# A change to a kernel

A Trainium2 kernel in Tile. Each change is traced through the code before it is run; then its result is given, and at the end why.

## The inputs

From the reference program:

~~~python
D_MODEL = 2048
BATCH = 1
SEQ = 256
DEPTH = 2
N_MIXERS = 3
HEAD_DIM = 64
ROPE_DIM = HEAD_DIM // 4
ROPE_THETA = 500000.0
NORM_EPS = 1e-5
A_HEADS = D_MODEL // HEAD_DIM
A_KV_HEADS = A_HEADS // 8
A_GROUP = A_HEADS // A_KV_HEADS
A_WIDTH = A_HEADS * HEAD_DIM
A_KV_WIDTH = A_KV_HEADS * HEAD_DIM
A_IN = 2 * A_WIDTH + 2 * A_KV_WIDTH
A_WINDOW = 128
A_QBLOCK = 128
B_HEADS = D_MODEL // HEAD_DIM
B_KV_GROUPS = 4
B_GROUP = B_HEADS // B_KV_GROUPS
B_WIDTH = B_HEADS * HEAD_DIM
B_KV_WIDTH = B_KV_GROUPS * HEAD_DIM
B_N_BRANCH = 3
B_IN = 2 * B_WIDTH + 6 * B_KV_WIDTH + B_N_BRANCH * B_HEADS
CMP_BLOCK = 32
CMP_STRIDE = 16
CMP_HIDDEN = 4 * HEAD_DIM
SLC_BLOCK = 64
SLC_TOPK = 16
B_WINDOW = 512
B_QBLOCK = 64
WIN_QBLOCK = 128
C_WIDTH = D_MODEL
C_IN = 4 * C_WIDTH
CONV_WIDTH = 3
N_A = (DEPTH + 2) // N_MIXERS
N_B = (DEPTH + 1) // N_MIXERS
N_C = DEPTH // N_MIXERS
kernel_name = "hybrid_swa_nsa_shortconv_trunk"
~~~

The reference program's inputs, by name, type and shape:

~~~text
x: float32 [1, 256, 2048]
positions: int32 [1, 256]
norm_w: float32 [2, 2048]
final_norm_w: float32 [2048]
a_w_in: float32 [1, 2048, 4608]
a_sinks: float32 [1, 32]
a_w_out: float32 [1, 2048, 2048]
b_w_in: float32 [1, 2048, 5728]
b_cmp_k_pos: float32 [1, 32, 64]
b_cmp_k_w1: float32 [1, 2048, 256]
b_cmp_k_w2: float32 [1, 256, 64]
b_cmp_v_pos: float32 [1, 32, 64]
b_cmp_v_w1: float32 [1, 2048, 256]
b_cmp_v_w2: float32 [1, 256, 64]
b_w_out: float32 [1, 2048, 2048]
c_w_in: float32 [0, 2048, 8192]
c_conv_w: float32 [0, 3, 2048]
c_w_out: float32 [0, 2048, 2048]
~~~

## The kernel

This version passes the check below. Parts that the changes do not touch are left out, as marked.

~~~python
import math
from collections import deque
from contextlib import ExitStack
import numpy as np
import concourse.bass as bass
import concourse.tile as tile
from concourse import mybir
from concourse._compat import with_exitstack
F32 = mybir.dt.float32
F32R = mybir.dt.float32r
I32 = mybir.dt.int32
AF = mybir.ActivationFunctionType
OP = mybir.AluOpType
AX = mybir.AxisListType
P = 128
D = 2048
KT = D // P
NT = 2
S = NT * P
NG = 4
HPG = 8
HD = 64
NB = 512
EPS = 1e-5
NEG = -3.0e38
FLOOR = -1.0e38
NC_CMP = 15
CH = 256
KEYS_B = 2 * S + 16
INV_FREQ = [1.0, 0.1939227432012558, 0.03760603070259094, 0.007292664609849453,
            0.0014142135623842478, 0.00027424818836152554, 5.3182957344688475e-05,
            1.0313385246263351e-05]
MAGIC = 12582912.0
TWO_PI = (6.28125, 0.0019350051879882812, 3.019916050561733e-07)
@with_exitstack
def trunk(ctx: ExitStack, tc: tile.TileContext, x, positions, norm_w, final_norm_w,
          a_w_in, a_sinks, a_w_out, b_w_in, kc_pos, kc_w1, kc_w2, vc_pos, vc_w1, vc_w2,
          b_w_out, consts, out):
    nc = tc.nc
    PE, ACT, DVE, POOL, SP = nc.tensor, nc.scalar, nc.vector, nc.gpsimd, nc.sync
    sb = ctx.enter_context(tc.tile_pool(name="sb", bufs=1))
    pp = ctx.enter_context(tc.tile_pool(name="pp", bufs=1, space=bass.MemoryType.PSUM))
    def acc_bank(name):
        return pp.tile([P, NB], F32, tag="acc", name=name, bufs=3)
    def s_bank(name):
        return pp.tile([P, NB], F32, tag="s", name=name, bufs=2)
    def t_bank(name, dt=F32):
        return pp.tile([P, 4, P], dt, tag="t", name=name, bufs=2)
    def dram(ap, off, pattern):
        return bass.AP(tensor=ap.tensor, offset=ap.offset + off, ap=pattern)
    def copy(out, in_, scale=1.0):
        ACT.activation(out, in_, AF.Copy, scale=scale)
    pos_i = sb.tile([P, NT], I32, name="pos_i")
    POOL.dma_start(pos_i, dram(positions, 0, [[1, P], [P, NT]]))
    cst = sb.tile([P, P + 8], F32, name="cst")
    SP.dma_start(cst, dram(consts, 0, [[CW, P], [1, P + 8]]))
    ident = cst[:, 0:P]
    xt = [sb.tile([P, D], F32, name=f"x{t}") for t in range(NT)]
    for h in range(2):
        for t in range(NT):
            SP.dma_start(xt[t][:, h * 1024:(h + 1) * 1024],
                         dram(x, t * P * D + h * 1024, [[D, P], [1, 1024]]))
        if h == 0:
            nw = sb.tile([32, 512], F32, tag="q32", name="nw", bufs=2)[:, 0:P]
            SP.dma_start(nw, dram(norm_w, 0, [[P, 32], [1, P]]))
    sinks = sb.tile([P, 32], F32, name="sinks")
    POOL.dma_start(sinks, dram(a_sinks, 0, [[0, P], [1, 32]]))
    identr = sb.tile([P, P], F32R, name="identr")
    DVE.tensor_copy(identr, ident)
    nhalf = sb.tile([P, 1], F32, name="nhalf")
    DVE.memset(nhalf, -0.5)
    posf = sb.tile([P, NT], F32, name="posf")
    DVE.tensor_copy(posf, pos_i)
    ang = sb.tile([P, NT, 8], F32, name="ang")
    for t in range(NT):
        DVE.tensor_scalar(ang[:, t], cst[:, P:P + 8], posf[:, t:t + 1], None, op0=OP.mult)
    red = sb.tile([P, 2, NT, 8], F32, name="red")
    rnd = sb.tile([P, 2, NT, 8], F32, name="rnd")
    for i, shift in enumerate((0.0, 0.25)):
        DVE.tensor_scalar(rnd[:, i], ang, 1.0 / (2.0 * math.pi), shift, op0=OP.mult, op1=OP.add)
        DVE.tensor_scalar(rnd[:, i], rnd[:, i], MAGIC, None, op0=OP.add)
        DVE.tensor_scalar(rnd[:, i], rnd[:, i], -MAGIC, None, op0=OP.add)
        src = ang
        for c in TWO_PI:
            DVE.scalar_tensor_tensor(red[:, i], rnd[:, i], -c, src, op0=OP.mult, op1=OP.add)
            src = red[:, i]
        if i:
            DVE.tensor_scalar(red[:, i], red[:, i], math.pi / 2, None, op0=OP.add)
    lim = float(np.nextafter(np.float32(math.pi), np.float32(0)))
    DVE.tensor_scalar(red, red, lim, -lim, op0=OP.min, op1=OP.max)
    cs = sb.tile([P, NT, 2, 8], F32, name="cs")
    sn = sb.tile([P, NT, 2, 8], F32, name="sn")
# ... lines 93 to 96 left out
    mask = sb.tile([P, 4, P], F32, name="mask")
    mask_c = sb.tile([P, NT, 16], F32, name="mask_c")
    for m in (mask, mask_c):
        POOL.memset(m, 0.0)
    for m in (mask[:, 0], mask[:, 2]):
        POOL.affine_select(out=m, in_=m, pattern=[[-1, P]], compare_op=OP.is_ge, fill=NEG,
                           base=0, channel_multiplier=1)
    POOL.affine_select(out=mask[:, 3], in_=mask[:, 3], pattern=[[1, P]], compare_op=OP.is_ge,
                       fill=NEG, base=-1, channel_multiplier=-1)
    for t in range(NT):
        POOL.affine_select(out=mask_c[:, t], in_=mask_c[:, t], pattern=[[-16, 16]],
                           compare_op=OP.is_ge, fill=NEG, base=P * t - 31, channel_multiplier=1)
    mflat = mask.rearrange("p a b -> p (a b)")
    nsink = sb.tile([P, 32], F32, name="nsink")
    DVE.tensor_scalar(nsink, sinks, -1.0, None, op0=OP.mult)
    gT = sb.tile([P, 32], F32, name="gT")
    tb = t_bank("nwT")
    PE.transpose(tb[:, 0, 0:32], nw, ident[0:32, 0:32])
    copy(gT, tb[:, 0, 0:32])
    urgent, queue = deque(), deque()
    state = {"credit": 0.0, "rate": 0.0}
    flags = set()
    def run_one():
        if urgent:
# ... lines 121 to 132 left out
    def background():
        state["credit"] = min(state["credit"] + state["rate"], 2 * state["rate"] + 200)
        while state["credit"] > 0:
            c = run_one()
            if c is None:
                state["credit"] = min(state["credit"], 0.0)
                return
            state["credit"] -= c
    def need(flag):
        while flag not in flags:
            c = run_one()
            assert c is not None, flag
    def new_hT():
        return (sb.tile([P, KT, S], F32R, tag="hT_hi", name="hT_hi"),
                sb.tile([P, KT, S], F32R, tag="hT_lo", name="hT_lo"))
    ssq = [sb.tile([P, NT, 4], F32, name=f"ssq{i}") for i in range(3)]
    rms = [sb.tile([P, NT], F32, name=f"r{i}") for i in range(3)]
    rq = [sb.tile([P, NT], F32, name=f"rq{i}") for i in range(2)]
    rh = [sb.tile([P, NT], F32, name=f"rh{i}") for i in range(2)]
    rbc = sb.tile([P, S], F32, name="rbc")
    def square(i, t, j):
        junk = sb.tile([P, NB], F32, tag="q32", name="junk", bufs=2)
        ACT.activation(junk, xt[t][:, j * NB:(j + 1) * NB], AF.Square, accum_out=ssq[i][:, t, j:j + 1])
    def rstd(i):
        ms = sb.tile([P, NT], F32, tag="ms", name="ms", bufs=2)
        DVE.tensor_reduce(ms, ssq[i], AX.X, OP.add)
        DVE.tensor_scalar(ms, ms, 1.0 / D, EPS, op0=OP.mult, op1=OP.add)
        POOL.tensor_tensor(out=rms[i], in0=ms, in1=nhalf.to_broadcast([P, NT]), op=OP.pow)
    def scales(i):
        rstd(i)
        DVE.tensor_scalar(rq[i], rms[i], HD ** -0.5, None, op0=OP.mult)
        DVE.tensor_scalar(rh[i], rms[i], 0.5, None, op0=OP.mult)
    def scale_rows(i):
        tb = t_bank("rbc")
        for t in range(NT):
            PE.transpose(tb[:, t, :], rh[i][:, t:t + 1].to_broadcast([P, P]), ident)
        copy(rbc, tb[:, 0:2, :].rearrange("p a b -> p (a b)"))
    def hT_col(i, hT, t, j):
        tb = t_bank("xT")
        for k in range(4):
            kt = 4 * j + k
            PE.transpose(tb[:, k, :], xt[t][:, kt * P:(kt + 1) * P], ident)
        for k in range(4):
            kt = 4 * j + k
            g = gT[:, i * KT + kt:i * KT + kt + 1]
            hi = hT[0][:, kt, t * P:(t + 1) * P]
            copy(hi, tb[:, k, :], scale=g)
            DVE.scalar_tensor_tensor(hT[1][:, kt, t * P:(t + 1) * P], tb[:, k, :], g, hi.bitcast(F32),
                                     op0=OP.mult, op1=OP.subtract)
    steps = []
    class Step:
        pass
    def load(st):
        raw = sb.tile([P, 1024], F32, tag="raw", name="raw", bufs=4)
        st.raw = raw
        st.dma(raw)
    def split(st):
        n = st.cols
        st.hi = sb.tile([P, 1024], F32R, tag="w_hi", name="w_hi", bufs=3)
        st.lo = sb.tile([P, 1024], F32R, tag="w_lo", name="w_lo", bufs=3)
        copy(st.hi[:, 0:n], st.raw[:, 0:n])
        DVE.tensor_sub(st.lo[:, 0:n], st.raw[:, 0:n], st.hi[:, 0:n])
    def w_dma(w, row0, nk, col0, ncol, width):
        def dma(raw):
            SP.dma_start(raw[:, 0:nk * ncol].rearrange("p (k n) -> p k n", k=nk),
                         dram(w, row0 * width + col0, [[width, P], [P * width, nk], [1, ncol]]))
        return dma
    def add_steps(w, width, col0, kind, act, post, before=None):
        blk = {}
        def mk(i):
            st = Step()
            st.cols = 1024
            st.dma = w_dma(w, i * 2 * P, 2, col0, NB, width)
            def half(b):
                if before:
                    before(i)
                hT = act()
                if i == 0:
                    blk[b] = acc_bank(f"acc{b}")
                ps = blk[b]
                for kk in range(2):
                    kt = 2 * i + kk
                    wh, wl = (w_[:, kk * NB:(kk + 1) * NB] for w_ in (st.hi, st.lo))
                    for pi, (ai, w_) in enumerate(((0, wh), (0, wl), (1, wh))):
                        first = kt == 0 and pi == 0
                        last = kt == KT - 1 and pi == 2
                        if kind == "tok":
                            PE.matmul(ps, hT[ai][:, kt, b * P:(b + 1) * P], w_, start=first, stop=last)
                        else:
                            for f in range(2):
                                fc = (2 * b + f) * P
                                PE.matmul(ps[:, f * S:(f + 1) * S], w_[:, fc:fc + P], hT[ai][:, kt, :],
                                          start=first and f == 0, stop=last, skip_group_check=True)
                if i == KT // 2 - 1:
                    post(b, ps)
            st.halves = [lambda: half(0), lambda: half(1)]
            return st
        for i in range(KT // 2):
            steps.append(mk(i))
    def rope(v, t, nh):
        tmp = sb.tile([P, 2, HPG, 16], F32, tag="rope", name="rope")
        a, b = tmp[:, 0, 0:nh, :], tmp[:, 1, 0:nh, :]
        def bc(tab, lo, n):
            return tab[:, t].rearrange("p a b -> p (a b)")[:, None, lo:lo + n].to_broadcast([P, nh, n])
        POOL.tensor_tensor(out=a, in0=v[:, :, 0:16], in1=bc(cs, 0, 16), op=OP.mult)
        POOL.tensor_tensor(out=b[:, :, 0:8], in0=v[:, :, 8:16], in1=bc(sn, 0, 8), op=OP.mult)
        POOL.tensor_tensor(out=b[:, :, 8:16], in0=v[:, :, 0:8], in1=bc(sn, 8, 8), op=OP.mult)
        POOL.tensor_tensor(out=v[:, :, 0:16], in0=a, in1=b, op=OP.add)
    qs = {}
    def post_q(layer, g):
        def post(t, ps):
            q32 = sb.tile([P, HPG, HD], F32, tag="q32", name="q32", bufs=2)
            copy(q32.rearrange("p h d -> p (h d)"), ps, scale=rq[layer][:, t:t + 1])
            rope(q32, t, HPG)
            s = sb.tile([P, HPG, 2, HD], F32R, tag="qs", name="qs", bufs=2)
            copy(s[:, :, 0, :], q32)
            DVE.tensor_sub(s[:, :, 1, :], q32, s[:, :, 0, :])
            qs[layer, g, t] = s
            flags.add(("q", layer, g, t))
        return post
    def q_transposed(layer, g, t):
        s = qs.pop((layer, g, t))
        qT = sb.tile([P, HPG, P], F32R, tag="qT", name="qT", bufs=2)
        for h in range(2):
            tb = t_bank("qT", F32R)
            for i in range(4):
                PE.transpose(tb[:, i, :], s[:, 4 * h + i].rearrange("p a d -> p (a d)"), identr)
            copy(qT[:, 4 * h:4 * h + 4, :], tb.bitcast(F32))
            yield 230.0
        return qT
    def key_stack(k32, n, name):
        s = sb.tile([P, 2, NG, 2, HD], F32R, tag="qs", name=name, bufs=2)
        src = k32[0:n, :, None, :].to_broadcast([n, NG, 2, HD])
        copy(s[0:n, 0], src)
        DVE.tensor_sub(s[0:n, 1], src, s[0:n, 0])
        return s
    def keys_to(kT, s, off):
        for hl in range(2):
            tb = t_bank("kT", F32R)
            for g in range(NG):
                PE.transpose(tb[:, g, :], s[:, hl, g].rearrange("p a d -> p (a d)"), identr)
            copy(kT[:, :, hl, off:off + P], tb.bitcast(F32))
            yield 230.0
    def post_kv(layer, kT, offs, vt):
        def post(t, ps):
            k32 = sb.tile([P, HPG, HD], F32, tag="q32", name="k32", bufs=2)[:, 0:NG]
            copy(k32.rearrange("p h d -> p (h d)"), ps[:, 0:256], scale=rms[layer][:, t:t + 1])
            DVE.tensor_scalar(vt()[:, t, :], ps[:, 256:512], rms[layer][:, t:t + 1], None, op0=OP.mult)
            rope(k32, t, NG)
            s = key_stack(k32, P, "kstack")
            urgent.append(keys_to(kT(), s, offs[t]))
        return post
    us = {}
    def post_z(layer, g):
        def post(b, ps):
            if b == 0:
                us[layer, g] = sb.tile([P, 4, S], F32, tag="u", name="u", bufs=2)
            u = us[layer, g][:, 2 * b:2 * b + 2, :]
            DVE.tensor_tensor(u, ps.rearrange("p (a b) -> p a b", a=2),
                              rbc[:, None, :].to_broadcast([P, 2, S]), op=OP.mult)
            th = sb.tile([P, 2, S], F32, tag="q32", name="th", bufs=2)
            ACT.activation(th, u, AF.Tanh)
            DVE.scalar_tensor_tensor(u, th, 1.0, u, op0=OP.add, op1=OP.mult)
            if b == 1:
                flags.add(("z", layer, g))
        return post
    def new_aT():
        return (sb.tile([P, KT, S], F32R, tag="aT_hi", name="aT_hi"),
                sb.tile([P, KT, S], F32R, tag="aT_lo", name="aT_lo"))
    def finalize(layer, g, t, pv, aT):
        while ("z", layer, g) not in flags:
            yield None
        u = us[layer, g][:, :, t * P:(t + 1) * P]
        DVE.tensor_tensor(u, u, pv, op=OP.mult)
        hi = aT[0][:, 4 * g:4 * g + 4, t * P:(t + 1) * P]
        copy(hi, u)
        DVE.tensor_sub(aT[1][:, 4 * g:4 * g + 4, t * P:(t + 1) * P], u, hi)
        flags.add(("a", layer, g, t))
        yield 0.0
    def evac(i, out, in_):
        if i % 2:
            DVE.tensor_copy(out, in_)
        else:
            copy(out, in_)
    def pt_tile():
        return sb.tile([P, 4, P], F32, tag="pt", name="pt", bufs=4)
    def pv_pair(pv, v, pts, first, last):
        for par in range(2):
            PE.matmul(pv[par * HD:(par + 1) * HD], v, pts[par], start=first, stop=last)
    def a_scores(g, t, kT, qT, par, sm, nm, den):
# ... lines 323 to 340 left out
        es = sb.tile([P, 4], F32, tag="es", name="es", bufs=2)
# ... lines 342 to 344 left out
        DVE.tensor_tensor(den, den, es, op=OP.add)
        DVE.reciprocal(den, den)
        POOL.tensor_tensor(out=sm[0][:, :, 0:n], in0=sm[0][:, :, 0:n],
                           in1=den[:, :, None].to_broadcast([P, 4, n]), op=OP.mult)
        yield 0.0
    def p_transposed(sms, br, off, k):
        pts = []
        for par in range(2):
            tb = t_bank("pT")
            for i in range(4):
                PE.transpose(tb[:, i, :], sms[par][br][:, i, off:off + P], ident)
            pt = pt_tile()
            evac(par + k, pt, tb)
            pts.append(pt)
            yield 440.0
        return pts
    def sm_tile():
        return sb.tile([P, 4, S], F32, tag="sm", name="sm", bufs=4)
    def pv_blocks(sms, blocks, pv, close):
        prev = None
        for k, (br, off, v) in enumerate(blocks):
            pts = yield from p_transposed(sms, br, off, k)
            if prev:
                pv_pair(pv, *prev, prev_first, False)
                yield 900.0
            prev, prev_first = (v, pts), k == 0
        pv_pair(pv, *prev, prev_first, close)
        yield 900.0
    def zip_pieces(a, b):
        live = [x_ for x_ in (a, b) if x_ is not None]
        while live:
            for x_ in list(live):
                try:
                    yield next(x_)
                except StopIteration:
                    live.remove(x_)
    def pv_bank():
        return pp.tile([P, 4, P], F32, tag="pv", name="pv", bufs=1)
    def a_front(g, t, kT, box):
        while ("q", 0, g, t) not in flags:
            yield None
        qT = yield from q_transposed(0, g, t)
        sms = []
        for par in range(2):
            sm = [sm_tile()]
            nm = sb.tile([P, 4], F32, tag="nm", name="nm", bufs=4)
            den = sb.tile([P, 4], F32, tag="den", name="den", bufs=4)
            yield from a_scores(g, t, kT, qT, par, sm, nm, den)
            sms.append(sm)
        box.append(sms)
    def a_back(g, t, vt, sms, aT):
        pv = pv_bank()
        gs = slice(g * HD, (g + 1) * HD)
        yield from pv_blocks(sms, [(0, i * P, vt[:, t - i, gs]) for i in range(t + 1)], pv, True)
        yield from finalize(0, g, t, pv, aT)
    def pipeline(units, front, back):
        prev = None
        for u in units + [None]:
            box = []
            fr = front(*u, box) if u else None
            bk = back(*prev[0], prev[1]) if prev else None
            yield from zip_pieces(fr, bk)
            prev = (u, box[0]) if u else None
    A_IN = a_w_in.shape[2]
    hT0 = new_hT()
    kTA = sb.tile([P, NG, 2, KEYS_B], F32R, tag="kT", name="kTA")
    vA = sb.tile([P, NT, NG * HD], F32, tag="va", name="vA")
    aTA = new_aT()
    def first_block(i):
        if i not in first_done:
            first_done.add(i)
            j = i // 2 + 1
            if j < 4:
                hT_col(0, hT0, i % 2, j)
            for t, jj in {0: [(0, 0), (0, 1)], 1: [(1, 0), (1, 1)], 2: [(0, 2), (0, 3)], 3: [(1, 2), (1, 3)]}.get(i, []):
                square(0, t, jj)
            if i == 4:
                scales(0)
            if i == 5:
                scale_rows(0)
    first_done = set()
    add_steps(a_w_in[0], A_IN, 2048, "tok", lambda: hT0,
              post_kv(0, lambda: kTA, (P, 0), lambda: vA), before=first_block)
    for g in range(NG):
        add_steps(a_w_in[0], A_IN, g * NB, "tok", lambda: hT0, post_q(0, g))
        add_steps(a_w_in[0], A_IN, 2560 + g * NB, "feat", lambda: hT0, post_z(0, g))
    nA = len(steps)
    hT1 = []
    def out_before(layer):
        def before(i):
            for t in range(NT):
                need(("a", layer, i // 2, t))
        return before
    def hT_gen(j):
        for t in range(NT):
            hT_col(1, hT1[0], t, j)
            yield 440.0
        flags.add(("hT", j))
        if j == 3:
            scales(1)
            yield 0.0
            scale_rows(1)
            yield 220.0
    def post_out_a(j):
        def post(t, ps):
            cols = slice(j * NB, (j + 1) * NB)
            DVE.tensor_tensor(xt[t][:, cols], ps, xt[t][:, cols], op=OP.add)
            square(1, t, j)
            if t == NT - 1:
                if not hT1:
                    hT1.append(new_hT())
                urgent.append(hT_gen(j))
        return post
    for j in range(4):
        add_steps(a_w_out[0], D, j * NB, "tok", lambda: aTA, post_out_a(j),
                  before=out_before(0) if j == 0 else None)
    nA_out = len(steps)
    B_IN = b_w_in.shape[2]
    hT_b = lambda: hT1[0]
    lay = {}
    def b_tiles():
        lay["kT"] = sb.tile([P, NG, 2, KEYS_B], F32R, tag="kT", name="kTB")
        lay["vs"] = sb.tile([P, NT, NG * HD], F32, tag="va", name="vs")
        lay["vw"] = sb.tile([P, NT, NG * HD], F32, tag="vw", name="vw")
        lay["kc"] = [room(NG * P).rearrange("p (g u) -> p g u", g=NG) for _ in range(2)]
        lay["vbd"] = sb.tile([P, NG, P], F32R, tag="vbd", name="vbd")
        lay["gate"] = sb.tile([P, NT, 3, 32], F32, tag="gate", name="gate")
        DVE.memset(lay["kT"][:, :, :, 271:272].bitcast(F32), 0.0)
        DVE.memset(lay["vbd"].bitcast(F32), 0.0)
    def kc_gen(t, s):
        for kind in range(2):
            tb = t_bank("kcT")
            for g in range(NG):
                PE.transpose(tb[:, g, :], s[:, kind * NG + g].rearrange("p a d -> p (a d)"), ident)
            for par in range(2):
                rows = slice(par * HD, (par + 1) * HD)
                evac(par, lay["kc"][kind][rows, :, t * HD:(t + 1) * HD], tb[rows, :, par::2])
            yield 440.0
        if t == NT - 1:
            for kind in range(2):
                yield from mlp_inputs(kind)
    def post_kc(t, ps):
        if t == 0:
            b_tiles()
        s = sb.tile([P, 2 * NG, 2, HD], F32, tag="qs", name="kcdup", bufs=2)
        DVE.tensor_scalar(s, ps.rearrange("p (a d) -> p a d", d=HD)[:, :, None, :].to_broadcast([P, 2 * NG, 2, HD]),
                          rms[1][:, t:t + 1], None, op0=OP.mult)
        urgent.append(kc_gen(t, s))
    mlp = {}
    POS = {0: kc_pos, 1: vc_pos}
    W1 = {0: kc_w1, 1: vc_w1}
    W2 = {0: kc_w2, 1: vc_w2}
    def room(n, rows=P):
        o = mlp["used"]
        mlp["used"] += n
        return mlp["room"][0:rows, o:o + n]
    def mlp_loads():
        mlp["X"] = sb.tile([P, KT * S], F32R, tag="aT_hi", name="X")
        mlp["room"] = sb.tile([P, KT * S], F32, tag="aT_lo", name="room")
        mlp["used"] = 0
        for kind in range(2):
            mlp["pos", kind] = room(P, KT)
            POOL.dma_start(mlp["pos", kind], dram(POS[kind], 0, [[P, KT], [1, P]]))
            mlp["w2", kind] = room(2 * HD).rearrange("p (a d) -> p a d", a=2)
            POOL.dma_start(mlp["w2", kind], dram(W2[kind], 0, [[HD, P], [P * HD, 2], [1, HD]]))
        mlp["fold"] = room(60, 122)
        POOL.dma_start(mlp["fold"], dram(consts, P + 8, [[CW, 122], [1, 60]]))
        mlp["sel"] = room(NG * HD, 60).rearrange("p (a d) -> p a d", a=NG)
        POOL.dma_start(mlp["sel"], dram(consts, P + 68, [[CW, 60], [HD, NG], [1, HD]]))
    def mlp_inputs(kind):
        tb = t_bank("posT")
        PE.transpose(tb[:, 0, 0:KT], mlp["pos", kind], ident[0:KT, 0:KT])
        X = mlp["X"][:, kind * 2048:kind * 2048 + KT * 122].rearrange("p (k m) -> p k m", k=KT)
        posT = tb[:, 0, 0:KT]
        copy(X[:, :, 60], posT)
        DVE.tensor_sub(X[:, :, 121], posT, X[:, :, 60])
        kcT = lay["kc"][kind]
        for g in range(NG):
            base = kcT[:, g, :]
            src = bass.AP(tensor=base.tensor, offset=base.offset, ap=[base.ap[0], [1, KT], [8, NC_CMP]])
            hi = X[:, :, g * NC_CMP:(g + 1) * NC_CMP]
            copy(hi, src)
            DVE.tensor_sub(X[:, :, 61 + g * NC_CMP:61 + (g + 1) * NC_CMP], src, hi)
            if g % 2:
                yield 60.0
        mlp["X", kind] = X
        flags.add(("X", kind))
        yield 0.0
    def mlp_tail(kind, ps):
        H = room(CH)
        copy(H[0:122], ps[0:122, 0:CH])
        yield 0.0
        tb = t_bank("hid")
        for ut in range(2):
            PE.matmul(tb[:, ut, 0:60], H[0:122, ut * P:(ut + 1) * P], mlp["fold"], start=True, stop=True)
        xg, x3 = (room(120).rearrange("p (a b) -> p a b", a=2) for _ in range(2))
        copy(xg, tb[:, 0:2, 0:60])
        DVE.tensor_tensor(x3, xg, xg, op=OP.mult)
        DVE.tensor_scalar(x3, x3, 0.044715, 1.0, op0=OP.mult, op1=OP.add)
        DVE.tensor_tensor(x3, x3, xg, op=OP.mult)
        ACT.activation(x3, x3, AF.Tanh, scale=math.sqrt(2.0 / math.pi))
        DVE.tensor_scalar(xg, xg, 0.5, None, op0=OP.mult)
        DVE.scalar_tensor_tensor(xg, x3, 1.0, xg, op0=OP.add, op1=OP.mult)
        yield 220.0
        yield 0.0
        tb = t_bank("cmp")
        for ut in range(2):
            PE.matmul(tb[0:60, 0, 0:HD], xg[:, ut, :], mlp["w2", kind][:, ut, :], start=ut == 0, stop=ut == 1)
        c32 = room(HD, 60)
        copy(c32, tb[0:60, 0, 0:HD])
        yield 220.0
        if kind == 0:
            s = sb.tile([P, 1024], F32R, tag="qs", name="cstack", bufs=2)[0:60, 0:256].rearrange(
                "p (a b d) -> p a b d", a=2, b=2)
            src = c32[:, None, :].to_broadcast([60, 2, HD])
            copy(s[:, 0], src)
            DVE.tensor_sub(s[:, 1], src, s[:, 0])
            yield 0.0
            tb = t_bank("ckT", F32R)
            for hl in range(2):
                PE.transpose(tb[:, hl, 0:60], s[:, hl].rearrange("p a d -> p (a d)"), identr[0:60, 0:60])
            for hl in range(2):
                copy(lay["kT"][:, :, hl, 256:271],
                     tb[:, hl, 0:60].bitcast(F32).rearrange("p (g c) -> p g c", g=NG))
            yield 110.0
            flags.add("kcmp")
        else:
            yield 0.0
            tb = t_bank("vsel")
            for g in range(NG):
                for b in range(2):
                    PE.matmul(tb[b * HD:(b + 1) * HD, g, 0:HD], mlp["sel"][:, g, :], c32, start=True, stop=True)
            vh = sb.tile([P, 1024], F32R, tag="qs", name="vh", bufs=2)[:, 0:256].rearrange("p (g d) -> p g d", g=NG)
            copy(vh, tb[:, :, 0:HD])
            for b in range(2):
                for hl in range(2):
                    rows = slice(b * HD + hl * 32, b * HD + hl * 32 + 32)
                    o = lay["vbd"][rows, :, b * HD:(b + 1) * HD]
                    if hl == 0:
                        copy(o, vh[rows].bitcast(F32))
                    else:
                        DVE.tensor_sub(o, tb[rows, :, 0:HD], vh[rows])
            yield 900.0
            flags.add("vcmp")
    def add_mlp(kind):
        box = {}
        def mk(i):
            st = Step()
            st.cols = 1024
            st.dma = w_dma(W1[kind][0], i * 4 * P, 4, 0, CH, CH)
            def half(b):
                if i == 0 and b == 0:
                    need(("X", kind))
                    box["ps"] = acc_bank("mlp")
                X = mlp["X", kind]
                ps = box["ps"]
                for kk in (2 * b, 2 * b + 1):
                    kt = 4 * i + kk
                    for pi, w_ in enumerate((st.hi, st.lo)):
                        PE.matmul(ps[0:122, 0:CH], X[:, kt, :], w_[:, kk * CH:(kk + 1) * CH],
                                  start=kt == 0 and pi == 0, stop=kt == KT - 1 and pi == 1)
                if i == 3 and b == 1:
                    urgent.append(mlp_tail(kind, ps))
            st.halves = [lambda: half(0), lambda: half(1)]
            return st
        for i in range(4):
            steps.append(mk(i))
    def gate_gen(g32):
        tb = t_bank("gate")
        for t in range(NT):
            PE.transpose(tb[:, t, 0:96], g32[:, t * P:(t + 1) * P], ident[0:96, 0:96])
        for t in range(NT):
            o = lay["gate"][:, t].rearrange("p a b -> p (a b)")
            ACT.activation(o, tb[:, t, 0:96], AF.Tanh, scale=rh[1][:, t:t + 1])
        DVE.tensor_scalar(lay["gate"], lay["gate"], 0.5, 0.5, op0=OP.mult, op1=OP.add)
        flags.add("gate")
        yield 220.0
    def add_gates():
        box = {}
# ... lines 624 to 627 left out
            def half(b):
                if i == 0 and b == 0:
                    box["ps"] = acc_bank("gates")
                ps, hT = box["ps"], hT_b()
                for kk in range(4 * b, 4 * b + 4):
                    kt = 8 * i + kk
                    wh, wl = (w_[:, kk * 96:(kk + 1) * 96] for w_ in (st.hi, st.lo))
                    for pi, (ai, w_) in enumerate(((0, wh), (0, wl), (1, wh))):
                        PE.matmul(ps[0:96, 0:S], w_, hT[ai][:, kt, :], start=kt == 0 and pi == 0,
                                  stop=kt == KT - 1 and pi == 2)
                if i == 1 and b == 1:
                    g32 = room(S, 96)
                    copy(g32, ps[0:96, 0:S])
                    urgent.append(gate_gen(g32))
# ... lines 642 to 645 left out
    def b_before(i):
        if i % 2 == 0:
            need(("hT", i // 2))
    def b_add(col, kind, post, before=None):
        add_steps(b_w_in[0], B_IN, col, kind, hT_b, post, before=before)
    aTB = []
# ... lines 652 to 699 left out
    def cmp_softmax(g, t, sc):
        mx = sb.tile([P, HPG], F32, tag="mx", name="mx")
        DVE.tensor_reduce(mx, sc, AX.X, OP.max)
        DVE.tensor_scalar(mx, mx, FLOOR, None, op0=OP.max)
# ... lines 704 to 709 left out
        POOL.tensor_tensor(out=sc, in0=sc, in1=mx[:, :, None].to_broadcast([P, HPG, 16]), op=OP.mult)
        pc = sb.tile([P, HPG, 2, 2, 16], F32R, tag="pc", name="pc")
        src = sc[:, :, None, :].to_broadcast([P, HPG, 2, 16])
# ... lines 713 to 715 left out
    def b_front(g, t, box):
        while ("q", 1, g, t) not in flags or "kcmp" not in flags or "gate" not in flags:
            yield None
        qT = yield from q_transposed(1, g, t)
        sms = []
        sc = sb.tile([P, HPG, 16], F32, tag="sc", name="sc", bufs=2)
        for par in range(2):
            sm = [sm_tile() for _ in range(2)]
            nm = sb.tile([P, 2, 4], F32, tag="nmb", name="nmb", bufs=4)
            den = sb.tile([P, 2, 4], F32, tag="denb", name="denb", bufs=4)
            yield from b_scores(g, t, qT, par, sm, nm, den, sc)
            sms.append(sm)
        pc = cmp_softmax(g, t, sc)
        yield 0.0
        box.append((sms, pc))
    def b_back(g, t, ctx_):
        sms, pc = ctx_
        if not aTB:
            aTB.append(new_aT())
        while "vcmp" not in flags:
            yield None
        gs = slice(g * HD, (g + 1) * HD)
        vs, vw = lay["vs"], lay["vw"]
        if t == 0:
            blocks = [(0, 0, vs[:, 0, gs]), (1, 0, vw[:, 0, gs])]
        else:
            blocks = [(0, 0, vs[:, 1, gs]), (0, P, vs[:, 0, gs]), (1, 0, vw[:, 0, gs]), (1, P, vw[:, 1, gs])]
        pv = pv_bank()
        yield from pv_blocks(sms, blocks, pv, False)
        tb = t_bank("pcT", F32R)
        for i in range(4):
            PE.transpose(tb[:, i, :], pc[:, 2 * i:2 * i + 2].rearrange("p a b c d -> p (a b c d)"), identr)
        pcT = sb.tile([P, 4, P], F32R, tag="pt", name="pcT", bufs=4)
        copy(pcT, tb.bitcast(F32))
        yield 230.0
        yield 0.0
        PE.matmul(pv.rearrange("p a b -> p (a b)"), lay["vbd"][:, g, :], pcT.rearrange("p a b -> p (a b)"),
                  start=False, stop=True)
        yield 220.0
        yield from finalize(1, g, t, pv, aTB[0])
    gf = {}
    def post_out_b(j):
        def post(t, ps):
            cols = slice(j * NB, (j + 1) * NB)
            if not gf:
                gf["t"] = sb.tile([P, KT * S], F32, tag="hT_hi", name="gf")[:, 0:D]
                POOL.dma_start(gf["t"], dram(final_norm_w, 0, [[0, P], [1, D]]))
            DVE.tensor_tensor(xt[t][:, cols], ps, xt[t][:, cols], op=OP.add)
            square(2, t, j)
            POOL.tensor_tensor(out=xt[t][:, cols], in0=xt[t][:, cols], in1=gf["t"][:, cols], op=OP.mult)
        return post
    for j in range(4):
        add_steps(b_w_out[0], D, j * NB, "tok", lambda: aTB[0], post_out_b(j),
                  before=out_before(1) if j == 0 else None)
    units = [(g, t) for g in range(NG) for t in range(NT)]
    queue.append(pipeline(units, lambda g, t, box: a_front(g, t, kTA, box),
                          lambda g, t, sms: a_back(g, t, vA, sms, aTA)))
    n = len(steps)
    AHEAD, LOADS = 2, 4
    for i, st in enumerate(steps):
        st.idx = i
    for i in range(min(LOADS, n)):
        load(steps[i])
    for t in range(NT):
        hT_col(0, hT0, t, 0)
    for i in range(AHEAD):
        split(steps[i])
    rates = [(0, 450.0), (nA, 900.0), (nA + 8, 600.0), (nA_out, 700.0), (nB, 1200.0)]
    for i, st in enumerate(steps):
        for start, r in rates:
            if i == start:
                state["rate"] = r
        if i == nA_out:
            mlp_loads()
        if i == nA + 8:
            queue.append(pipeline(units, b_front, b_back))
        if i + LOADS < n:
            load(steps[i + LOADS])
        if i + AHEAD < n:
            split(steps[i + AHEAD])
        for h in st.halves:
            h()
            background()
    rstd(2)
    for h in range(2):
        for t in range(NT):
            v = xt[t][:, h * 1024:(h + 1) * 1024]
            if t == 0:
                DVE.tensor_scalar(v, v, rms[2][:, t:t + 1], None, op0=OP.mult)
            else:
                copy(v, v, scale=rms[2][:, t:t + 1])
            SP.dma_start(dram(out, t * P * D + h * 1024, [[D, P], [1, 1024]]), v)
CW = P + 8 + 60 + NG * HD
def _consts():
    c = np.zeros((P, CW), np.float32)
    c[:, 0:P] = np.eye(P, dtype=np.float32)
    c[:, P:P + 8] = np.asarray(INV_FREQ, np.float32)
    fold = c[:, P + 8:P + 68]
    for m in range(60):
        fold[m, m] = 1.0
        fold[61 + m, m] = 1.0
    fold[60, :] = 1.0
    fold[121, :] = 1.0
    sel = c[:, P + 68:].reshape(P, NG, 4, 16)
    for g in range(NG):
        for j in range(NC_CMP):
            sel[g * NC_CMP + j, g, :, j] = 1.0
    return c
_INS = ["x", "positions", "norm_w", "final_norm_w", "a_w_in", "a_sinks", "a_w_out", "b_w_in",
        "b_cmp_k_pos", "b_cmp_k_w1", "b_cmp_k_w2", "b_cmp_v_pos", "b_cmp_v_w1", "b_cmp_v_w2", "b_w_out"]
def kernel(**inputs):
    import concourse.bacc as _bacc
    from concourse.bass_utils import run_bass_kernel_spmd as _run
    nc = _bacc.Bacc("TRN2", target_bir_lowering=False, num_devices=1)
    arrays, args = {}, []
    data = {name: np.ascontiguousarray(inputs[name]) for name in _INS}
    data["consts"] = _consts()
    for name, a in data.items():
        arrays[f"in_{name}"] = a
        args.append(nc.dram_tensor(f"in_{name}", a.shape, mybir.dt.from_np(a.dtype), kind="ExternalInput").ap())
    args.append(nc.dram_tensor("out_0", (1, S, D), F32, kind="ExternalOutput").ap())
    with tile.TileContext(nc) as tc:
        trunk(tc, *args)
    r = _run(nc, [arrays], core_ids=[0])
    return r.results[0]["out_0"]
~~~

## The check

Each version is built for the chip and then run in the instruction-level simulator with its race detector on. The run must end, and the outputs must be finite and agree with the reference within bounds. A version can fail by a data race, a semaphore race, a deadlock, NaN or inf, wrong values, a read of memory that it has not written, or a refusal by the build. The simulator fills memory that was never written with NaN and refuses most reads of bytes that still belong to an earlier tile. Tile gives a tile its slot at its first write; tiles of one tag take their slots in the order in which the code first writes them, while other ready work may be reordered; a deadlock over slots is found when the kernel is built.

## Change 1, to the kernel above

~~~diff
--- before.py
+++ after.py
@@ -1,3 +1,4 @@
+import heapq
 import math
 from collections import deque
 from contextlib import ExitStack
@@ -23,6 +24,7 @@
 NB = 512
 EPS = 1e-5
 NEG = -3.0e38
+FIRST, LAST = 1 << 20, -(1 << 20)
 FLOOR = -1.0e38
 NC_CMP = 15
 CH = 256
@@ -32,14 +34,240 @@
             1.0313385246263351e-05]
 MAGIC = 12582912.0
 TWO_PI = (6.28125, 0.0019350051879882812, 3.019916050561733e-07)
+def _sliced_shape(shape, idx):
+    idx = idx if isinstance(idx, tuple) else (idx,)
+    out, box, d = [], [], 0
+    for i in idx:
+        if i is None:
+            out.append(1)
+            continue
+        n = shape[d]
+        d += 1
+        if isinstance(i, slice):
+            r = range(*i.indices(n))
+            out.append(len(r))
+            box.append((r[0], r[-1] + 1))
+        else:
+            box.append((i, i + 1))
+    return tuple(out) + tuple(shape[d:]), tuple(box)
+def _rearranged_shape(shape, pattern, kw):
+    def parse(side):
+        groups, cur = [], None
+        for tok in side.replace("(", " ( ").replace(")", " ) ").split():
+            if tok == "(":
+                cur = []
+            elif tok == ")":
+                groups.append(cur)
+                cur = None
+            elif cur is None:
+                groups.append([tok])
+            else:
+                cur.append(tok)
+        return groups
+    lhs, rhs = (parse(s) for s in pattern.split("->"))
+    size = dict(kw)
+    for group, n in zip(lhs, shape):
+        free = [a for a in group if a not in size]
+        known = math.prod(size[a] for a in group if a in size)
+        for a in free:
+            size[a] = n // known
+    return tuple(math.prod(size[a] for a in g) for g in rhs)
+class View:
+    def __init__(self, base, steps, shape, dtype, box):
+        self.base, self.steps, self.shape, self.dtype, self.box = base, steps, tuple(shape), dtype, box
+    def _with(self, step, shape=None, dtype=None, box=None):
+        return View(self.base, self.steps + (step,), shape or self.shape, dtype or self.dtype, box or self.box)
+    def __getitem__(self, idx):
+        shape, box = _sliced_shape(self.shape, idx)
+        return self._with(lambda a: a[idx], shape, box=None if self.steps else box)
+    def rearrange(self, pattern, **kw):
+        return self._with(lambda a: a.rearrange(pattern, **kw), _rearranged_shape(self.shape, pattern, kw))
+    def bitcast(self, dt):
+        return self._with(lambda a: a.bitcast(dt), dtype=dt)
+    def to_broadcast(self, shape):
+        return self._with(lambda a: a.to_broadcast(shape), shape)
+    def strides(self, ap):
+        return self._with(lambda a: bass.AP(tensor=a.tensor, offset=a.offset, ap=[a.ap[0]] + ap),
+                          (self.shape[0],) + tuple(n for _, n in ap))
+    def resolve(self):
+        a = self.base.real()
+        for step in self.steps:
+            a = step(a)
+        return a
+class Tile(View):
+    def __init__(self, plan, pool, shape, dtype, tag, name, bufs, psum):
+        super().__init__(self, (), shape, dtype, None)
+        self.pool, self.tag, self.name, self.bufs, self.psum = pool, tag, name, bufs, psum
+        self.accesses, self.tile, self.left, self.made = [], None, 0, False
+        ring = plan.rings.setdefault((id(pool), tag), [])
+        self.before = ring[-1] if ring else None
+        self.old = ring[-bufs] if len(ring) >= bufs else None
+        ring.append(self)
+    def real(self):
+        if not self.made:
+            if self.before is not None:
+                self.before.real()
+            self.made = True
+            self.tile = self.pool.tile(list(self.shape), self.dtype, tag=self.tag, name=self.name, bufs=self.bufs)
+        return self.tile
+class Ring:
+    def __init__(self, plan, pool, psum=False):
+        self.plan, self.pool, self.psum = plan, pool, psum
+    def tile(self, shape, dtype, name, tag=None, bufs=1):
+        return Tile(self.plan, self.pool, shape, dtype, tag or name, name, bufs, self.psum)
+class Engine:
+    def __init__(self, plan, name, real):
+        self.plan, self.name, self.real = plan, name, real
+    def __getattr__(self, method):
+        return lambda *args, **kw: self.plan.record(self, method, args, kw)
+class Op:
+    pass
+def _overlap(a, b):
+    return a is None or b is None or all(x[0] < y[1] and y[0] < x[1] for x, y in zip(a, b))
+def _price(eng, method, args, kw, out, ins):
+    n = math.prod(out.shape[1:]) if out is not None else 0
+    if eng == "PE":
+        lhs = args[1] if len(args) > 1 else kw["lhsT"]
+        r = lhs.dtype == F32R
+        if method == "transpose":
+            return (out.shape[-1] * (1 if r else 2) / 2.4 + 2, 0)
+        if r:
+            return (max(n, 256) / 2.4 + 2, 0)
+        return (n * (4 if out.shape[0] > 64 else 2) / 2.4 + 2, 0)
+    if method == "dma_start":
+        return (1050 if eng == "POOL" else 60, 2200)
+    ptrs = sum(isinstance(kw.get(k), View) for k in ("scale", "bias", "scalar", "scalar1"))
+    ptrs += sum(isinstance(a, View) and math.prod(a.shape[1:]) == 1 and n > 2 for a in args[1:])
+    psum = any(v.base.psum for v in ins)
+    if eng == "ACT":
+        return (0.833 * n + (51 if psum else 93) + 93 * ptrs + (93 if "accum_out" in kw else 0), 0)
+    if eng == "DVE":
+        fast = method in ("tensor_copy", "tensor_scalar") and not psum
+        m = max(n, *(math.prod(v.shape[1:]) for v in ins)) if ins else n / 2
+        return ((0.52 if fast else 1.042) * m + 69 + 61 * ptrs + 10, 0)
+    return (1.667 * n + 185 + (300 if kw.get("op") == OP.pow else 0), 0)
+class Plan:
+    LATENCY = {"PE": 220, "ACT": 150, "DVE": 150, "POOL": 150, "SP": 0}
+    SLACK = {"PE": 400, "ACT": 0, "DVE": 0, "POOL": 0, "SP": 0}
+    BYTES_NS = 350.0
+    def __init__(self):
+        self.rings, self.ops, self.early = {}, [], 0
+    def record(self, eng, method, args, kw):
+        operands = list(enumerate(args)) + list(kw.items())
+        outs = [a for n, a in operands if isinstance(a, View) and n in (0, "out", "accum_out")]
+        ins = [a for n, a in operands if isinstance(a, View) and n not in (0, "out", "accum_out")]
+        op = Op()
+        op.i, op.eng, op.early = len(self.ops), eng.name, self.early
+        op.deps, op.order = set(), set()
+        def emit():
+            def real(a):
+                return a.resolve() if isinstance(a, View) else a
+            return getattr(eng.real, method)(*[real(a) for a in args], **{k: real(a) for k, a in kw.items()})
+        op.emit = emit
+        for vs, writes in ((ins, False), (outs, True)):
+            for v in vs:
+                b = v.base
+                if not b.accesses:
+                    if b.old is not None:
+                        op.deps.update(a[0] for a in b.old.accesses)
+                    if b.before is not None and b.before.accesses:
+                        op.order.add(b.before.accesses[0][0])
+                for j, box, wrote, who in b.accesses:
+                    if ((writes or wrote) and _overlap(v.box, box)) or (b.psum and who != eng.name):
+                        op.deps.add(j)
+        for vs, writes in ((ins, False), (outs, True)):
+            for v in vs:
+                v.base.accesses.append((op.i, v.box, writes, eng.name))
+        op.bases = {id(v.base): v.base for v in ins + outs}.values()
+        for b in op.bases:
+            b.left += 1
+        op.deps.discard(op.i)
+        op.order.discard(op.i)
+        big = [v for v in outs if v is not kw.get("accum_out")]
+        op.cost, op.tail = _price(eng.name, method, args, kw, big[0] if big else None, ins)
+        op.bytes = 0
+        if method == "dma_start":
+            v = (outs + ins)[0]
+            op.bytes = 4 * math.prod(v.shape)
+        self.ops.append(op)
+        return op
+    def order(self):
+        ops = self.ops
+        users = [[] for _ in ops]
+        left = [0] * len(ops)
+        ready = [0.0] * len(ops)
+        for op in ops:
+            left[op.i] = len(op.deps) + len(op.order)
+            for d in op.deps:
+                users[d].append((op.i, True))
+            for d in op.order:
+                users[d].append((op.i, False))
+        free = dict.fromkeys(self.LATENCY, 0.0)
+        waiting = {e: [] for e in free}
+        able = {e: [] for e in free}
+        events, dma_free = [0.0], 0.0
+        for op in ops:
+            if not left[op.i]:
+                heapq.heappush(waiting[op.eng], (0.0, op.i))
+        started = []
+        while events:
+            t = heapq.heappop(events)
+            moved = True
+            while moved:
+                moved = False
+                for e in free:
+                    if free[e] > t:
+                        continue
+                    while waiting[e] and waiting[e][0][0] <= t:
+                        i = heapq.heappop(waiting[e])[1]
+                        heapq.heappush(able[e], (i - ops[i].early, i))
+                    if not able[e]:
+                        if waiting[e]:
+                            heapq.heappush(events, waiting[e][0][0])
+                        continue
+                    i = heapq.heappop(able[e])[1]
+                    op = ops[i]
+                    op.start = t
+                    end = t + op.cost
+                    free[e] = end
+                    if op.bytes:
+                        dma_free = max(dma_free, end + 700) + op.bytes / self.BYTES_NS
+                        end = dma_free + 1500
+                    heapq.heappush(events, free[e])
+                    started.append((t, i))
+                    moved = True
+                    for u, data in users[i]:
+                        o = ops[u]
+                        at = t
+                        if data:
+                            at = end + (0 if o.eng == op.eng and not op.bytes
+                                        else self.LATENCY[op.eng] + self.SLACK[o.eng])
+                        ready[u] = max(ready[u], at)
+                        left[u] -= 1
+                        if not left[u]:
+                            heapq.heappush(waiting[o.eng], (ready[u], u))
+                            heapq.heappush(events, max(t, ready[u]))
+        assert len(started) == len(ops)
+        self.length = max(op.start + op.cost for op in ops)
+        return [ops[i] for _, i in started]
+    def emit(self):
+        for op in self.order():
+            op.emit()
+            for b in op.bases:
+                b.left -= 1
+                if not b.left:
+                    b.tile = None
 @with_exitstack
 def trunk(ctx: ExitStack, tc: tile.TileContext, x, positions, norm_w, final_norm_w,
           a_w_in, a_sinks, a_w_out, b_w_in, kc_pos, kc_w1, kc_w2, vc_pos, vc_w1, vc_w2,
           b_w_out, consts, out):
     nc = tc.nc
-    PE, ACT, DVE, POOL, SP = nc.tensor, nc.scalar, nc.vector, nc.gpsimd, nc.sync
-    sb = ctx.enter_context(tc.tile_pool(name="sb", bufs=1))
-    pp = ctx.enter_context(tc.tile_pool(name="pp", bufs=1, space=bass.MemoryType.PSUM))
+    plan = Plan()
+    PE, ACT, DVE, POOL, SP = (Engine(plan, n, e) for n, e in (
+        ("PE", nc.tensor), ("ACT", nc.scalar), ("DVE", nc.vector), ("POOL", nc.gpsimd), ("SP", nc.sync)))
+    sb = Ring(plan, ctx.enter_context(tc.tile_pool(name="sb", bufs=1)))
+    pp = Ring(plan, ctx.enter_context(tc.tile_pool(name="pp", bufs=1, space=bass.MemoryType.PSUM)), psum=True)
+    ctx.enter_context(tc.manual_schedule())
     def acc_bank(name):
         return pp.tile([P, NB], F32, tag="acc", name=name, bufs=3)
     def s_bank(name):
@@ -188,10 +416,12 @@
         st.dma(raw)
     def split(st):
         n = st.cols
+        plan.early = FIRST
         st.hi = sb.tile([P, 1024], F32R, tag="w_hi", name="w_hi", bufs=3)
         st.lo = sb.tile([P, 1024], F32R, tag="w_lo", name="w_lo", bufs=3)
         copy(st.hi[:, 0:n], st.raw[:, 0:n])
         DVE.tensor_sub(st.lo[:, 0:n], st.raw[:, 0:n], st.hi[:, 0:n])
+        plan.early = 0
     def w_dma(w, row0, nk, col0, ncol, width):
         def dma(raw):
             SP.dma_start(raw[:, 0:nk * ncol].rearrange("p (k n) -> p k n", k=nk),
@@ -217,12 +447,16 @@
                         first = kt == 0 and pi == 0
                         last = kt == KT - 1 and pi == 2
                         if kind == "tok":
+                            plan.early = LAST
                             PE.matmul(ps, hT[ai][:, kt, b * P:(b + 1) * P], w_, start=first, stop=last)
+                            plan.early = 0
                         else:
+                            plan.early = LAST
                             for f in range(2):
                                 fc = (2 * b + f) * P
                                 PE.matmul(ps[:, f * S:(f + 1) * S], w_[:, fc:fc + P], hT[ai][:, kt, :],
                                           start=first and f == 0, stop=last, skip_group_check=True)
+                            plan.early = 0
                 if i == KT // 2 - 1:
                     post(b, ps)
             st.halves = [lambda: half(0), lambda: half(1)]
@@ -520,8 +754,7 @@
         DVE.tensor_sub(X[:, :, 121], posT, X[:, :, 60])
         kcT = lay["kc"][kind]
         for g in range(NG):
-            base = kcT[:, g, :]
-            src = bass.AP(tensor=base.tensor, offset=base.offset, ap=[base.ap[0], [1, KT], [8, NC_CMP]])
+            src = kcT[:, g, :].strides([[1, KT], [8, NC_CMP]])
             hi = X[:, :, g * NC_CMP:(g + 1) * NC_CMP]
             copy(hi, src)
             DVE.tensor_sub(X[:, :, 61 + g * NC_CMP:61 + (g + 1) * NC_CMP], src, hi)
@@ -805,6 +1038,7 @@
             else:
                 copy(v, v, scale=rms[2][:, t:t + 1])
             SP.dma_start(dram(out, t * P * D + h * 1024, [[D, P], [1, 1024]]), v)
+    plan.emit()
 CW = P + 8 + 60 + NG * HD
 def _consts():
     c = np.zeros((P, CW), np.float32)
~~~

### Trace

1. Hunks in order.
 - `import heapq` and `FIRST, LAST`: names only.
 - The new block adds `View`, `Tile`, `Ring`, `Engine`, `_price` and `Plan`. Every instruction is now recorded, ordered by a simulated greedy schedule, and then emitted. All tags are touched.
 - `trunk`: the engines and the pools `sb`, `pp` are wrapped, and `tc.manual_schedule()` is entered.
 - `split`: its ops get `plan.early = FIRST`.
 - `add_steps`: its matmuls get `LAST`.
 - `mlp_inputs`: a `bass.AP` becomes `.strides([[1, KT], [8, NC_CMP]])`.
 - End of `trunk`: `plan.emit()`.

2. Shapes and boxes. Could a view carry a box that is too small? `__getitem__` takes a box only when `steps` is empty. A later slice keeps the first box through `box or self.box`, and a view that begins with a rearrange or bitcast keeps None, which counts as the whole tile. For `tb[rows, :, par::2]` with par = 1 the range is 1, 3, ..., 127, so the box is (1, 128). Boxes are therefore supersets of the bytes touched. The `.strides` access reaches 15 + 8·14 = 127 inside a row of 128, and its box is the `room` slice. Closed by `box=None if self.steps else box`.

3. Priority. The key is `i - ops[i].early`. `FIRST` moves the splits to the front, and `LAST`, being negative, moves the projection matmuls to the back. A priority breaks nothing if the dependency edges are complete, so the edges decide.

4. Edges within a tile. `((writes or wrote) and _overlap(v.box, box)) or (b.psum and who != eng.name)` gives RAW, WAR and WAW on overlapping boxes, and all cross-engine pairs on a PSUM tile. Two PE writes to disjoint boxes of one PSUM tile get no edge.

5. Edges between tiles of one tag. These sit under `if not b.accesses:`. Only the first recorded op of a tile receives `b.old.accesses` (slot reuse) and the `order` edge to the previous tile's first op. Question: can a second op of the tile, with a disjoint box, be placed before the first one? In `hT_col` the four writes are `PE.transpose(tb[:, k, :], ...)` with boxes (0,1), (1,2), (2,3), (3,4) in dim 1. k = 0 gets both ring edges. For k = 1, `b.accesses` holds only k = 0: same engine, no overlap, and the ring branch is skipped. So k = 1, 2, 3 depend only on `xt` and `ident`.

6. First trips of tag "t" (bufs 2), in recording order:
 - T0 = `nwT`, read by `copy(gT, ...)`.
 - T1 = `hT_col(0, hT0, 0, 0)`.
 - T2 = `hT_col(0, hT0, 1, 0)`.
 - T3 = `hT_col(0, hT0, 0, 1)`, from `first_block(0)`, since `j = i // 2 + 1` is 1.

 T1 and T3 read `xt[0]` columns 0:512 and 512:1024, both inside the first half DMA of x0.

7. DMA times in `order()`. SP issues cst, x0 half 0, x1 half 0 and then `nw`, because `nw` is loaded after the inner loop over t with h = 0. Transfers are serial through `dma_free`. Each x half is 128·1024·4 = 524288 bytes, about 1498 ns at 350 bytes per ns. So x0 half 0 finishes at least 1498 ns before `nw` does. POOL's small transfers do not reverse this.

8. PE when x0 half 0 lands:
 - T0's transpose depends on `nw` and is not ready.
 - T1 k = 0 has an order edge to T0's transpose, so it is not ready.
 - T1 k = 1, 2, 3 need only cst and x0, so they are ready.
 - T3 k = 1, 2, 3 need the same, so they are ready. T3 k = 0 waits for T1's reads.
 - T2 needs x1, so it is not ready.

 An fp32 transpose is priced 128·2/2.4 + 2 ≈ 109 ns, so six take about 650 ns, inside the 1498 ns window. PE places T1 k1..k3 and T3 k1..k3, and only then T0. The projection matmuls cannot fill the window: they need hT, and they carry `LAST`.

9. Does `real()` repair the order? It calls `self.before.real()`, so `pool.tile` runs for T0 before T1 and for T2 before T3. That orders only the tile() calls. A slot is taken at the first write, and the first writes are emitted T1, T3, T0.

10. Slots by first write. T1 takes one of the two slots and T3 takes the other. T0's transpose then needs a slot, so T1 or T3 must be released. Their readers are `copy(hi, tb[:, k, :], scale=g)` and the DVE subtraction, where `g` is a slice of `gT`. `gT` is written by `copy(gT, tb[:, 0, 0:32])`, which reads T0. The chain is: T0 waits for T1 or T3, these wait for gT, and gT waits for T0. The cycle is closed.

11. Check against the other reading, with slots bound in tile() order: T0 slot 0, T1 slot 1, T2 slot 0, T3 slot 1. T3 k = 1 on PE then waits for T1's release, which needs T1 k = 0 and its readers. T1 k = 0 stands later in the same PE stream, and its readers also need T0. PE would block on itself. The cycle remains, and it rests only on emission order being kept under `manual_schedule`, which its name and the purpose of `plan.emit()` indicate.

12. Other places with the same cause. `pv_pair` writes pv[0:64] and pv[64:128]; only par = 0 waits for the previous pv (bufs 1), so par = 1 may run ahead of `finalize`. In the "feat" branch, f = 1 (columns 256:512, start False) may run ahead of f = 0, which has start True. By the Trainium skill's page on PSUM, the start matmul clears the written bits of the whole bank, so a partial sum placed earlier would be overwritten by the next matmul. That is a possible wrong value, met later.

13. Lines left out: the bodies of `run_one`, `a_scores`, `b_scores`, `add_gates` and `cmp_softmax` are wholly or partly not visible. They are recorded after, or have no part in, steps 6 to 10.

14. Memory and operand rules: tile shapes, tags and bufs are passed through unchanged, so the footprint does not grow. The operands resolve to the same access patterns on the same engines.

15. Weighing. The inversion on tag "t" follows from a deterministic schedule with a margin of some 850 ns, and it occurs at the first transposes. The cycle through `gT` leaves no schedule that proceeds. The pv inversion and the bank clearing come later and are only possible. The forecast is a deadlock over PSUM slots, which the build should find.

Verdict before the run: it deadlocks (chance of passing: 4 in 100).

### Result

The version deadlocked.

~~~text
DeadlockException: Deadlock detected!
Tile xT_146 (needed by I-154, InstMatmult from kernel.py::165) is waiting for a slot of tag 't' of pool 'pp' (bufs=2); all of that tag's slots are held by xT_138, xT_147.
Tile raw_222 (needed by I-223, InstDMACopy from kernel.py::165) is waiting for a slot of tag 'raw' (without tag= or offset=, a tile's tag is its name) of pool 'sb' (bufs=4); all of that tag's slots are held by raw_79, raw_81, raw_83, raw_85.
If the tiles on a line above must be live at the same time, raise bufs= for their tag or give some of them another tag.
  line 1071, in kernel: with tile.TileContext(nc) as tc:
~~~

## Trying a fix

Steps 5 to 10 found it. `xT_138`, `xT_146` and `xT_147` fit T1, T2 and T3: `I-154` then is a later transpose of T2, x1 having landed before `nw`, with T0 behind it. `raw_222` follows. Step 12's places share the cure: bind later ops to the first.

~~~diff
--- before.py
+++ after.py
@@ -173,4 +173,6 @@
                     if b.before is not None and b.before.accesses:
                         op.order.add(b.before.accesses[0][0])
+                else:
+                    op.order.add(b.accesses[0][0])
                 for j, box, wrote, who in b.accesses:
                     if ((writes or wrote) and _overlap(v.box, box)) or (b.psum and who != eng.name):
~~~

Every later op of a tile now starts after its first op, which carries the ring edges, so first writes follow ring order and the old tile's accesses precede them. The start matmul in the feat branch also precedes f = 1. The edges point backwards in recording, so no cycle arises, and no space is added. What remains is a left-out body whose tiles are created in another order than first used, or a later fault hidden so far; a pass is more likely. Chance of passing: 77 in 100.

The patched version passed the check.

The pass confirms that binding every later access to a tile's first cures the fault for the check. It does not test the `pv` and feat cases of step 12 on their own, and the patched version was not run on a chip. The change stands whole. It gives up placing a tile's disjoint accesses ahead of its first, also in tiles that never share a slot. The printed code shows no further place to mend.

## Why change 1 failed

The rule that decides the case is the check's: a tile takes its slot at its first write. An ordering pass must therefore put the ring's constraints ahead of whichever write comes first, not only ahead of the write recorded first. Before the change no such pass stood in between: the instructions went to Tile in code order, and Tile keeps the first writes of one tag in that order.

On a chip. The build stops while the instructions are being ordered, so no program exists and nothing reaches a chip.

The trace in hindsight. Step 5 decided it. Step 8 is false in "only then T0": the second tile's k = 1..3 depend on x1, which lands about 47 ns (16384 bytes / 350) before `nw`, so its k = 1, priced at about 109 ns, starts before T0; k = 2 and 3 come after T0, whose index is lower. Step 9's "T1, T3, T0" should therefore be T1, T3, T2, and step 10's first waiter is T2. Step 11's alternative, slots bound in tile() order, does not fit the message, in which the third tile already holds a slot while the second waits. Steps 6 and 7 hold. Step 12's two inversions are possible in the failing version, though the build stopped before it could show them; in the patched version the new order edge puts par = 1 behind par = 0 and f = 1 behind f = 0.

To carry over. When a kernel reorders its own instructions, check that every access to a tile, not just its first recorded one, is ordered behind the constraints that guard its slot; disjoint writes to one tile can otherwise take slots of a shared tag out of order.
